# Decoder trunk layer: gated causal convolution, multiscale pooling, squared-ReLU feed-forward

A Trainium2 kernel in Tile, and a series of changes to it. Each change is traced through the code, then its result is given.

Activations stay transposed in SBUF: `xT` holds 16 blocks of 128 channels by `T` = 288 columns, of which 256 are prompt rows and 32 are sample rows. Each `gemm` takes weight blocks streamed from HBM, with weights and activations split into high and low float32r parts, and adds three products per block on TensorE, mostly into the two banks of an `acc` tile. VectorE and ScalarE evacuate the banks and, with GpSimd, compute the gate, the convolution, the pooling windows, the norms and the squared ReLU between the matrix products. PSUM is fully assigned: four banks to `acc`, two to the `cv` tag and two to the `ms` tag. The framework derives every semaphore from tile accesses, `tc.issue_after` adds issue order on one engine, and the last part forms the row scale of the final norm and multiplies `xT` by it before storing.

## The reference

~~~python
import jax, jax.numpy as jnp
from jax import lax
import numpy as np
D_MODEL = 2048
BATCH = 1
SEQ = 256
DEPTH = 1
DEC_BATCH = 8
DEC_SEQ = 4
PAST_LEN = 2048
PAGE_SIZE = 128
D_MIX = D_MODEL
D_CONV = D_MIX // 2
N_CONV_HEADS = 4
D_POOL = D_MIX - D_CONV
N_POOL_GROUPS = 4
POOL_GROUP_W = D_POOL // N_POOL_GROUPS
POOL_WINDOWS = (2, 4, 8, 16)
POOL_MAX = 16
CONV_W = 31
D_FF = 4 * D_MODEL
D_IN = 2 * D_CONV + D_POOL
EPS = 1e-6
kernel_name = "hymba_style_conformer_conv_multiscale_pool_decoder_step"
def rmsnorm(x, g):
    xf = x.astype(jnp.float32)
    y = xf * lax.rsqrt(jnp.mean(xf * xf, axis=-1, keepdims=True) + EPS)
    return (y * g.astype(jnp.float32)).astype(x.dtype)
def layernorm(x, g, b):
    xf = x.astype(jnp.float32)
    mu = jnp.mean(xf, axis=-1, keepdims=True)
    var = jnp.mean(jnp.square(xf - mu), axis=-1, keepdims=True)
    y = (xf - mu) * lax.rsqrt(var + EPS)
    return (y * g.astype(jnp.float32) + b.astype(jnp.float32)).astype(x.dtype)
def depthwise_causal_conv(u_ext, w, b):
    c = u_ext.shape[-1]
    y = lax.conv_general_dilated(
        u_ext, w[:, None, :].astype(u_ext.dtype), window_strides=(1,), padding="VALID",
        dimension_numbers=("NWC", "WIO", "NWC"), feature_group_count=c)
    return y + b
def multiscale_pool(z_ext, pos0):
    bsz, L, _ = z_ext.shape
    H = POOL_MAX - 1
    T = L - H
    zf = z_ext.astype(jnp.float32).reshape(bsz, L, N_POOL_GROUPS, POOL_GROUP_W)
    cs = jnp.concatenate([jnp.zeros_like(zf[:, :1]), jnp.cumsum(zf, axis=1)], axis=1)
    win = jnp.array(POOL_WINDOWS, dtype=jnp.int32)
    hi = H + 1 + jnp.arange(T, dtype=jnp.int32)
    lo = hi[:, None] - win[None, :]
    g_idx = jnp.arange(N_POOL_GROUPS)[None, :]
    s = cs[:, hi] - cs[:, lo, g_idx]
    pos = pos0 + jnp.arange(T, dtype=jnp.int32)
    cnt = jnp.minimum(win[None, :], pos[:, None] + 1).astype(jnp.float32)
    d = s / cnt[None, :, :, None] - zf[:, H:]
    return d.astype(z_ext.dtype)
def trunk_layer(x, hist_conv, hist_pool, pos0, norm1_g, w_in, b_in, conv_w, conv_b,
                ln_g, ln_b, pool_w, pool_scale, w_out, norm2_g, w_ff1, w_ff2):
    bsz, T, _ = x.shape
    h = rmsnorm(x, norm1_g)
    proj = jnp.einsum("btd,de->bte", h, w_in) + b_in
    a, gate, z = proj[..., :D_CONV], proj[..., D_CONV:2 * D_CONV], proj[..., 2 * D_CONV:]
    u = a * jax.nn.sigmoid(gate)
    u_ext = jnp.concatenate([hist_conv.astype(u.dtype), u], axis=1)
    c = jax.nn.silu(layernorm(depthwise_causal_conv(u_ext, conv_w, conv_b), ln_g, ln_b))
    z_ext = jnp.concatenate([hist_pool.astype(z.dtype), z], axis=1)
    d = multiscale_pool(z_ext, pos0)
    p = jnp.einsum("btgc,gce->btge", d, pool_w).reshape(bsz, T, D_POOL) * pool_scale
    mix = jnp.concatenate([c, p], axis=-1)
    x = x + jnp.einsum("btm,md->btd", mix, w_out)
    h2 = rmsnorm(x, norm2_g)
    f = jnp.square(jax.nn.relu(jnp.einsum("btd,df->btf", h2, w_ff1)))
    x = x + jnp.einsum("btf,fd->btd", f, w_ff2)
    return x, u_ext[:, -(CONV_W - 1):], z_ext[:, -(POOL_MAX - 1):]
def setup_inputs(seed: int = 0) -> dict:
    key = jax.random.key(seed)
    ks = jax.random.split(key, 20)
    n = jax.random.normal
    f32 = jnp.float32
    return {
        "x_prompt": n(ks[0], (BATCH, SEQ, D_MODEL), f32),
        "x_sample": n(ks[1], (DEC_BATCH, DEC_SEQ, D_MODEL), f32),
        "state_conv": 0.5 * n(ks[2], (DEPTH, DEC_BATCH, CONV_W - 1, D_CONV), f32),
        "state_pool": n(ks[3], (DEPTH, DEC_BATCH, POOL_MAX - 1, D_POOL), f32),
        "norm1_g": 1.0 + 0.02 * n(ks[4], (DEPTH, D_MODEL), f32),
        "w_in": n(ks[5], (DEPTH, D_MODEL, D_IN), f32) * D_MODEL ** -0.5,
        "b_in": 0.02 * n(ks[6], (DEPTH, D_IN), f32),
        "conv_w": n(ks[7], (DEPTH, CONV_W, D_CONV), f32) * CONV_W ** -0.5,
        "conv_b": 0.02 * n(ks[8], (DEPTH, D_CONV), f32),
        "ln_g": 1.0 + 0.02 * n(ks[9], (DEPTH, D_CONV), f32),
        "ln_b": 0.02 * n(ks[10], (DEPTH, D_CONV), f32),
        "pool_w": n(ks[11], (DEPTH, N_POOL_GROUPS, POOL_GROUP_W, POOL_GROUP_W), f32) * POOL_GROUP_W ** -0.5,
        "pool_scale": 1.0 + 0.1 * n(ks[12], (DEPTH, D_POOL), f32),
        "w_out": n(ks[13], (DEPTH, D_MIX, D_MODEL), f32) * D_MIX ** -0.5,
        "norm2_g": 1.0 + 0.02 * n(ks[14], (DEPTH, D_MODEL), f32),
        "w_ff1": n(ks[15], (DEPTH, D_MODEL, D_FF), f32) * D_MODEL ** -0.5,
        "w_ff2": n(ks[16], (DEPTH, D_FF, D_MODEL), f32) * D_FF ** -0.5,
        "norm_f": 1.0 + 0.02 * n(ks[17], (D_MODEL,), f32),
    }
def reference(x_prompt, x_sample, state_conv, state_pool, norm1_g, w_in, b_in, conv_w, conv_b,
              ln_g, ln_b, pool_w, pool_scale, w_out, norm2_g, w_ff1, w_ff2, norm_f):
    xp, xs = x_prompt, x_sample
    conv_p, pool_p, conv_s, pool_s = [], [], [], []
    zc = jnp.zeros((BATCH, CONV_W - 1, D_CONV), x_prompt.dtype)
    zp = jnp.zeros((BATCH, POOL_MAX - 1, D_POOL), x_prompt.dtype)
    for l in range(DEPTH):
        params = (norm1_g[l], w_in[l], b_in[l], conv_w[l], conv_b[l], ln_g[l], ln_b[l],
                  pool_w[l], pool_scale[l], w_out[l], norm2_g[l], w_ff1[l], w_ff2[l])
        xp, cp, pp = trunk_layer(xp, zc, zp, 0, *params)
        xs, cs_, ps_ = trunk_layer(xs, state_conv[l], state_pool[l], PAST_LEN, *params)
        conv_p.append(cp); pool_p.append(pp); conv_s.append(cs_); pool_s.append(ps_)
    y_prompt = rmsnorm(xp, norm_f)
    y_sample = rmsnorm(xs, norm_f)
    new_conv_prompt = jnp.stack(conv_p, axis=0)
    new_pool_prompt = jnp.stack(pool_p, axis=0)
    new_conv_sample = jnp.stack(conv_s, axis=0)
    new_pool_sample = jnp.stack(pool_s, axis=0)
    return (y_prompt, y_sample, new_conv_prompt, new_pool_prompt, new_conv_sample, new_pool_sample)
_drawn_inputs = setup_inputs
def setup_inputs(seed=0):
    import zlib
    import numpy as np
    out = dict(_drawn_inputs(seed))
    spreads = {}
    factors = {'conv_b': 3.792, 'ln_g': 6.448, 'ln_b': 7.948, 'norm2_g': 3.435, 'norm_f': 2.812}
    for name, (base, spread) in spreads.items():
        noise = np.random.default_rng([zlib.crc32(name.encode()), seed]).standard_normal(out[name].shape)
        drawn = base * np.exp(spread * noise) if base else spread * noise
        out[name] = __import__('jax').numpy.asarray(drawn.astype(out[name].dtype))
    for name, factor in factors.items():
        out[name] = (out[name] * factor).astype(out[name].dtype)
    return out
~~~

## The kernel

This version passes the check below.

~~~python
import itertools
from contextlib import ExitStack, contextmanager, nullcontext
import concourse.bass as bass
import concourse.tile as tile
from concourse import mybir
from concourse._compat import with_exitstack
from concourse.masks import make_identity
F32 = mybir.dt.float32
F32R = mybir.dt.float32r
AF = mybir.ActivationFunctionType
ALU = mybir.AluOpType
AX = mybir.AxisListType
PSUM = bass.MemoryType.PSUM
P = 128
D = 2048
SEQ = 256
NB, NS = 8, 4
T = SEQ + NB * NS
TB = T // 3
DC = DP = 1024
DFF = 8192
CW = 31
CH = CW - 1
PH = 15
POOL_MAX = 16
EPS = 1e-6
KT = D // P
N8 = DC // P
WINDOWS = (2, 4, 8, 16)
FCH = 2048
US = CH + NS
UO = CH + SEQ
UL = UO + NB * US
ZS = PH + NS
ZO = PH + SEQ
ZL = ZO + NB * ZS
LATER = 1000000
GROUPS = (3, 2, 1, 0)
SEQUENCE = [(_s[0], int(_s[1])) for _s in "c0 c1 c2 c3 c4 p3 c5 p2 P3 c6 p1 P2 p0 P1 c7 P0".split()]
def weight_blocks():
    yield "pool_w", 0, (0, P)
    for kind, i in SEQUENCE:
        if kind != "P":
            cols = (i * P, DC + i * P) if kind == "c" else (2 * DC + 2 * i * P, 2 * DC + (2 * i + 1) * P)
            for r in range(0, D, 1024):
                yield "w_in", r, cols
    for r in (DC, 0):
        for c in range(0, D, 256):
            yield "w_out", r, (c, c + P)
    for ch in range(0, DFF, FCH):
        for c in range(ch, ch + FCH, 256):
            for r in range(0, D, 1024):
                yield "w_ff1", r, (c, c + P)
        for c in range(0, D, 256):
            for r in range(ch, ch + FCH, 1024):
                yield "w_ff2", r, (c, c + P)
TURN = "110100" * 4 + "01" * 6 + "1100" * 3
WAYS = {"c2": "GVGV", "c3": "GDGG", "c4": "GDGD", "p3": "GDDG", "c5": "GDGD", "c": "GGGV", "p": "GVVG", "w0": "VV", "w": "GG", "ff": "VV"}
VEC = (("norm1_g", 16), ("b_in", 24), ("conv_b", 8), ("ln_g", 8), ("ln_b", 8), ("pool_scale", 8), ("norm2_g", 16), ("norm_f", 16))
OFF, NV = {}, 0
for _k, _n in VEC:
    OFF[_k] = NV
    NV += _n
NG = VEC[0][1]
CWO = NV
NV += N8 * CW
@with_exitstack
def trunk_kernel(ctx: ExitStack, tc: tile.TileContext, io):
    nc = tc.nc
    const = ctx.enter_context(tc.tile_pool(name="const", bufs=1))
    rowp = ctx.enter_context(tc.tile_pool(name="rowp", bufs=2))
    wraw = ctx.enter_context(tc.tile_pool(name="wraw", bufs=6))
    wspl = ctx.enter_context(tc.tile_pool(name="wspl", bufs=5))
    actp = ctx.enter_context(tc.tile_pool(name="actp", bufs=8))
    tmpp = ctx.enter_context(tc.tile_pool(name="tmpp", bufs=8))
    prdp = ctx.enter_context(tc.tile_pool(name="prdp", bufs=2))
    acc = ctx.enter_context(tc.tile_pool(name="acc", bufs=2, space=PSUM))
    cvp = ctx.enter_context(tc.tile_pool(name="cvp", bufs=2, space=PSUM))
    msp = ctx.enter_context(tc.tile_pool(name="msp", bufs=1, space=PSUM))
    seen = {}
    def nm(s):
        seen[s] = seen.get(s, 0) + 1
        return f"{s}{seen[s]}"
    @contextmanager
    def later(by=LATER):
        tc.cur_priority += by
        yield
        tc.cur_priority -= by
    def row(name):
        return rowp.tile([P, T], F32, name=nm(name), tag="row")
    def rows(t):
        return t[:, 1:3, :], t[:, 0:4:3, :]
    def act2(name, **kw):
        return rows(actp.tile([P, 4, T], F32R, name=nm(name), **(kw or {"tag": "act"})))
    def tmp(name, n=T, tag="tmp", bufs=2):
        return tmpp.tile([P, n], F32, name=nm(name), tag=tag, bufs=bufs)
    def ms(name):
        return msp.tile([P, 2, 512], F32, name=nm(name), tag="ms")
    def f32(t):
        return t.bitcast(F32)
    def both(r):
        return r[:, None, :T].to_broadcast([P, 2, T])
    def windows(ap, n):
        (step, parts), (far, groups), (near, size) = ap.ap
        return bass.AP(ap.tensor, ap.offset, [[step, parts], [far, groups], [near, size - n + 1], [near, n]])
    def samples(ap, n):
        return ap.rearrange("p (b t) -> p b t", t=n)
    vec = const.tile([P, NV], F32, name="vec")
    xT = const.tile([P, KT, T], F32, name="xT")
    u_all = const.tile([P, N8, UL], F32, name="u_all")
    zp = ctx.enter_context(tc.tile_pool(name="zp", bufs=1))
    z_all = zp.tile([P, N8, ZL], F32, name="z_all", tag="z")
    def v(key, j):
        return vec[:, OFF[key] + j : OFF[key] + j + 1]
    def raw_tile():
        return wraw.tile([P, 4, 256], F32, name=nm("wr"), tag="wr")
    blocks = iter(range(5, io["w"].shape[0]))
    def load():
        src, raw = io["w"][next(blocks)], []
        for h in range(2):
            raw.append((raw_tile(), src[:, 4 * h : 4 * h + 4, :]))
            nc.sync.dma_start(*raw[-1])
        return raw
    def load_pool(g):
        raw, src = raw_tile(), io["w"][0]
        nc.sync.dma_start(raw[:, 0:2, :], src[:, 2 * g : 2 * g + 2, :])
        return raw
    raws = []
    def by_pair(t):
        return t[:].rearrange("p (i k) c -> p i k c", i=2)
    def first_weights(k, queue, blocks):
        src = io["w"][1 + k // 8 : 4 + k // 8 : 2].rearrange("b p k c -> p b k c")
        queue.dma_start(raws[k // 2][:, blocks], src[:, blocks, k % 8 : k % 8 + 2, :])
    def first_load(k):
        raws.append(by_pair(raw_tile()))
        nc.sync.dma_start(xT[:, k : k + 2, :], io["xT"][:, k : k + 2, :])
        if k:
            first_weights(k, nc.sync, slice(0, 2))
        else:
            first_weights(k, nc.scalar, slice(0, 1))
            first_weights(k, nc.sync, slice(1, 2))
    nc.sync.dma_start(vec[:, 0:NG], io["vec"][:, 0:NG])
    for k in range(0, 12, 2):
        first_load(k)
    ones = const.tile([P, P], F32, name="ones")
    nc.vector.memset(ones, 1.0 / DC)
    few = const.tile([P, 1], F32, name="few")
    def load_table(func, src):
        return nc.scalar.activation(few[: src.shape[0], :], src, func)
    load_table(AF.Sqrt, ones[:, 0:1])
    warm = ms("warm")
    for j in range(9):
        nc.tensor.matmul(warm[:, 0, 0:P], ones, ones, start=True, stop=True)
    ident = const.tile([TB, TB], F32, name="ident", padded_shape=[TB, TB + 40])
    make_identity(nc, ident)
    rcnt = const.tile([P, 2 * POOL_MAX - 3], F32, name="rcnt")
    for w in WINDOWS:
        for t in range(w - 1):
            nc.gpsimd.memset(rcnt[:, w - 2 + t : w - 1 + t], w / (t + 1))
    nc.gpsimd.memset(u_all[:, :, 0:CH], 0.0)
    means = const.tile([P, P], F32R, name="means")
    nc.vector.tensor_scalar(means, ones, DC / D, None, op0=ALU.mult)
    cst = const.tile([P, 32], F32, name="cst")
    unit = const.tile([P, P], F32R, name="unit")
    eps, mean_d = cst[:, 0:1], cst[:, 1:2]
    nc.vector.memset(eps, EPS)
    nc.vector.memset(mean_d, 1.0 / D)
    def inverse_root(mean, half, y):
        nc.scalar.activation(y, mean, AF.Abs_reciprocal_sqrt, bias=eps[: y.shape[0], :])
        nc.vector.scalar_tensor_tensor(out=half, in0=y, scalar=-0.5, in1=y, op0=ALU.mult, op1=ALU.mult)
        nc.vector.scalar_tensor_tensor(out=half, in0=mean, scalar=EPS, in1=half, op0=ALU.add, op1=ALU.mult)
        nc.vector.scalar_tensor_tensor(out=y, in0=half, scalar=1.5, in1=y, op0=ALU.add, op1=ALU.mult)
    def rsqrt_sums(parts, scale, after=None):
        pq = ms("pt")
        pt = pq[:, 0, :]
        for n, t in enumerate(parts):
            for j in range(3):
                last = mm(pt[:TB, j : j + 1], t[:, j * TB : (j + 1) * TB], ones[:, 0:1], start=n + j == 0, stop=n == len(parts) - 1 and j == 2)
        st = const.tile([TB, 12], F32, name=nm("st"))
        s = [st[:, 3 * j : 3 * j + 3] for j in range(4)]
        nc.vector.tensor_scalar(s[0], pt[:TB, 0:3], scale * DC, EPS, op0=ALU.mult, op1=ALU.add)
        nc.scalar.activation(s[1], s[0], AF.Sqrt)
        if after is not None:
            load_table(after, s[1][:, 0:1])
        nc.vector.reciprocal(s[2], s[1])
        nc.vector.tensor_tensor(s[3], s[2], s[2], op=ALU.mult)
        nc.vector.scalar_tensor_tensor(out=s[3], in0=s[3], scalar=-0.5, in1=s[0], op0=ALU.mult, op1=ALU.mult)
        nc.vector.scalar_tensor_tensor(out=s[2], in0=s[3], scalar=1.5, in1=s[2], op0=ALU.add, op1=ALU.mult)
        return s[2], pq[:, 1, :T], last
    def spread(sums):
        s, pr, _ = sums
        for j in range(3):
            last = mm(pr[:, j * TB : (j + 1) * TB], s[:, j : j + 1].to_broadcast([TB, P]), ident, start=j == 0, stop=j == 2)
        return pr, last
    turns = {}
    def split_part(raw, src, hi, lo, way):
        nc.scalar.copy(hi, raw)
        if way == "D":
            nc.scalar.activation(lo, f32(hi), AF.Copy, scale=-1.0)
            nc.gpsimd.dma_start(lo, src, accum_op=ALU.add)
        elif way == "V":
            nc.vector.tensor_tensor(lo, raw, f32(hi), op=ALU.subtract)
        else:
            for j in range(0, raw.shape[1], 2):
                nc.gpsimd.tensor_tensor(lo[:, j : j + 2, :], raw[:, j : j + 2, :], f32(hi[:, j : j + 2, :]), op=ALU.subtract)
    def spl():
        return [wspl.tile([P, 4, 256], F32R, name=nm("w" + part), tag="w" + part) for part in ("hi", "lo")]
    def columns(hi, lo, k, m):
        return hi[:, k, m * P : (m + 1) * P], lo[:, k, m * P : (m + 1) * P]
    def split(halves, stage="ff"):
        parts = []
        for raw, src in halves:
            turns[stage] = turns.get(stage, -1) + 1
            parts.append(spl())
            ways = WAYS.get(stage) or WAYS[stage[0]]
            split_part(raw, src, *parts[-1], ways[turns[stage] % len(ways)])
        return lambda k, m: columns(*parts[k // 4], k % 4, m)
    chain = []
    def mm(*args, **kw):
        with tc.issue_after(chain[-1]) if chain else nullcontext():
            last = nc.tensor.matmul(*args, **kw)
        if chain:
            chain[0] = last.ins
        return last
    def gemm(banks, rhs, added=None, m_outer=False, between={}, classes="", by_part=False):
        n = len(rhs)
        gets = ready.pop(0)
        todo, begins = [], {}
        if by_part:
            for k in range(0, n, 2):
                sets = [range(len(banks))] if k else [range(2), range(2, len(banks))]
                for last, ms_ in enumerate(sets, 1 - len(sets)):
                    for part, (w, x) in enumerate(((0, 0), (1, 0), (0, 1))):
                        if last == 0:
                            begins[len(todo)] = (k, None, k + 1)[part]
                        todo += [(k + (1 - d if x else d), m, w, x) for m in ms_ for d in range(2)]
        else:
            pairs = [(k, m) for k in range(0, n, 2) for m in range(len(banks))]
            if m_outer:
                pairs.sort(key=lambda km: km[1])
            for k, m in pairs:
                if m == 0:
                    begins[len(todo)] = k
                todo += [(k + d, m, w, x) for d, w, x in ((0, 0, 0), (1, 0, 0), (0, 1, 0), (1, 1, 0), (1, 0, 1), (0, 0, 1))]
        head = todo[: len(classes)]
        for j, c in enumerate(classes):
            todo[j] = next(p for p in head if (p[0] + p[3]) % 2 == int(c))
            head.remove(todo[j])
        if added:
            at = next(j for j, p in enumerate(todo) if p[1] == 1)
            todo[at:at] = [(n, 1, None, x) for x in range(2)]
        ends = {m: [f(j for j, p in enumerate(todo) if p[1] == m) for f in (min, max)] for m in range(len(banks))}
        ahead = None
        for j, (k, m, w, x) in enumerate(todo):
            if begins.get(j) in between:
                ahead = between[begins[j]]()
            with tc.issue_after(ahead.ins) if ahead is not None and not chain else nullcontext():
                last = mm(banks[m][:, :T], unit if w is None else gets[k // 8](k % 8, m)[w], added[x] if w is None else rhs[k][x], start=j == ends[m][0], stop=j == ends[m][1])
        ready.extend(itertools.islice(weights, 1))
        return last.ins
    def bank2():
        return acc.tile([P, 2, 512], F32, name=nm("ac"), tag="ac")
    def each(bk):
        return [bk[:, m, :] for m in range(2)]
    def halves(x2):
        return [(x2[0][:, m, :], x2[1][:, m, :]) for m in range(2)]
    hx, firsts = [], []
    def first_split(k0):
        firsts.append([by_pair(t) for t in spl()])
        raw, hi, lo = raws[k0 // 2], *firsts[k0 // 2]
        blocks = [slice(i, i + 1) for i in range(2)] if k0 < 4 else [slice(0, 2)]
        hx.extend(halves(act2("hx")))
        nc.scalar.copy(hi[:, blocks[0]], raw[:, blocks[0]])
        for k in range(k0, k0 + 2):
            if k == 0:
                nc.vector.tensor_scalar(hx[k][0], xT[:, k, :], v("norm1_g", k), None, op0=ALU.mult)
            else:
                nc.scalar.activation(hx[k][0], xT[:, k, :], AF.Copy, scale=v("norm1_g", k))
        for b in blocks[1:]:
            nc.scalar.copy(hi[:, b], raw[:, b])
        for b in blocks:
            nc.vector.tensor_tensor(lo[:, b], raw[:, b], f32(hi[:, b]), op=ALU.subtract)
        for k in (k0 + 1, k0):
            hh, hl = hx[k]
            nc.vector.scalar_tensor_tensor(out=hl, in0=xT[:, k, :], scalar=v("norm1_g", k), in1=f32(hh), op0=ALU.mult, op1=ALU.subtract)
    for k in range(0, KT, 2):
        if k >= 12:
            first_load(k)
        first_split(k)
    nc.sync.dma_start(vec[:, NG:NV], io["vec"][:, NG:NV])
    korder = [2 * g + m for g in GROUPS for m in range(2)]
    def pool_weights(g):
        raw, (hi, lo) = load_pool(g), spl()
        split_part(raw[:, 0:2, :], None, hi[:, 0:2, :], lo[:, 0:2, :], "V")
        return lambda k, m: columns(hi, lo, k, m)
    def weight_groups():
        yield [lambda k, m, h=h: [t[:, m // 2, k % 2, m % 2 * P : (m % 2 + 1) * P] for t in firsts[4 * h + k // 2]] for h in range(2)]
        for kind, i in SEQUENCE[2:]:
            yield [pool_weights(i)] if kind == "P" else [split(load(), f"{kind}{i}") for _ in range(2)]
        for j in range(8):
            get = split(load(), f"w{j}")
            yield [lambda k, m, get=get: get(korder[k], m)]
        for _ in range(8):
            yield [split(load())]
        for _ in range(2 * DFF // 256):
            yield [split(load()) for _ in range(2)]
    weights = weight_groups()
    ready = [next(weights)]
    scratch = z_all[:].rearrange("p k t -> p (k t)")[:, 0 : 5 * 2 * T].rearrange("p (n k t) -> p n k t", n=5, t=T)
    tot = [scratch[:, 0], scratch[:, 1]]
    def squares():
        nc.scalar.copy(scratch[:, :, :, 0:1], f32(firsts[2][0])[:, 1, 1, 0:10].rearrange("p (n k t) -> p n k t", n=5, t=1))
        for q in range(8):
            xq = xT[:, 2 * q : 2 * q + 2, :]
            a = q // 4
            dst = scratch[:, 2 + q % 3] if q % 4 else tot[a]
            nc.scalar.activation(dst, xq, AF.Square)
            if q % 4:
                nc.vector.tensor_tensor(tot[a], tot[a], dst, op=ALU.add)
        nc.vector.tensor_tensor(tot[0], tot[0], tot[1], op=ALU.add)
        nc.vector.tensor_tensor(tot[0][:, 0, :], tot[0][:, 0, :], tot[0][:, 1, :], op=ALU.add)
        return [tot[0][:, 0, :]]
    rb = row("rb")
    cs, pcs = [], []
    sum_c = tmpp.tile([P, 2, T], F32, name="sum_c", tag="ag2", bufs=2)
    def history(i):
        nc.sync.dma_start(u_all[:, i, UO:UL], io["hist_c"][:, i, :])
    def conv_products(i, **kw):
        history(i)
        banks = each(bank2())
        gemm(banks, hx, **kw)
        return banks
    def conv_pair(i, banks):
        up = u_all[:, i, 0:UO]
        us = samples(u_all[:, i, UO:UL], US)
        ta, gate = [b[:, :T] for b in banks]
        for b in (gate, ta):
            nc.vector.tensor_tensor(b, b, rb, op=ALU.mult)
        tg = tmpp.tile([P, 2, T], F32, name=nm("tg"), tag="ag", bufs=2)[:, 0, :]
        nc.scalar.activation(tg, gate, AF.Sigmoid, bias=v("b_in", 8 + i))
        for out, a, b in ((up[:, CH:UO], ta[:, :SEQ], tg[:, :SEQ]), (us[:, :, CH:US], samples(ta[:, SEQ:T], NS), samples(tg[:, SEQ:T], NS))):
            nc.vector.scalar_tensor_tensor(out=out, in0=a, scalar=v("b_in", i), in1=b, op0=ALU.add, op1=ALU.mult)
        if i % 2 == 0:
            cs.append(actp.tile([P, 2, T], F32, name=nm("c"), tag="c", bufs=4))
        c = cs[i // 2][:, i % 2, :]
        with later():
            if i % 2 == 0:
                pcs.append(cvp.tile([P, 2, SEQ], F32, name=nm("pc"), tag="cv"))
            pc = pcs[i // 2][:, i % 2, :]
            cwv = vec[:, CWO + i * CW : CWO + (i + 1) * CW]
            nc.scalar.activation(pc, up[:, 0:SEQ], AF.Identity, bias=v("conv_b", i), scale=cwv[:, 0:1])
            for w in range(1, CW):
                dst = pc if w < CW - 1 else c[:, 0:SEQ]
                nc.vector.scalar_tensor_tensor(out=dst, in0=up[:, w : w + SEQ], scalar=cwv[:, w : w + 1], in1=pc, op0=ALU.mult, op1=ALU.add)
            prd = prdp.tile([P, NB, NS, CW + 1], F32, name=nm("prd"), tag="prd")
            nc.scalar.activation(prd[:, :, :, CW], ones[:, 0 : NB * NS].rearrange("p (b t) -> p b t", t=NS), AF.Identity, bias=v("conv_b", i), scale=0.0)
            nc.gpsimd.tensor_tensor(prd[:, :, :, 0:CW], windows(us, CW), cwv[:, None, None, :].to_broadcast([P, NB, NS, CW]), op=ALU.mult)
            cso = c[:, SEQ:T]
            nc.vector.tensor_reduce(samples(cso, NS), prd, axis=AX.X, op=ALU.add)
            if i % 2 and 1 < i < N8 - 1:
                for m in range(2):
                    nc.gpsimd.tensor_tensor(sum_c[:, m, :], (cs[0] if i == 3 else sum_c)[:, m, :], cs[i // 2][:, m, :], op=ALU.add)
            if i == N8 - 2:
                for part in (sum_c[:, 1, :], c):
                    nc.gpsimd.tensor_tensor(sum_c[:, 0, :], sum_c[:, 0, :], part, op=ALU.add)
    dd = {}
    def pool_group(g):
        nc.sync.dma_start(z_all[:, 2 * g : 2 * g + 2, ZO:ZL], io["hist_p"][:, 2 * g : 2 * g + 2, :])
        bk = bank2()
        gemm(each(bk), hx)
        z = z_all[:, 2 * g : 2 * g + 2, :]
        tz = tmpp.tile([P, 2, T], F32, name=nm("tz"), tag="ag", bufs=2)
        nc.vector.tensor_tensor(tz, bk[:, :, :T], both(rb), op=ALU.mult)
        for m in range(2):
            b_in = v("b_in", 16 + 2 * g + m)
            nc.scalar.activation(z[:, m, PH:ZO], tz[:, m, 0:SEQ], AF.Identity, bias=b_in)
            nc.scalar.activation(samples(z[:, m, ZO:ZL], ZS)[:, :, PH:ZS], samples(tz[:, m, SEQ:T], NS), AF.Identity, bias=b_in)
        s, w = z, 1
        while w < WINDOWS[g]:
            s2 = tmpp.tile([P, 2, ZL], F32, name=nm("s"), tag="s", bufs=2)
            for m in range(2):
                nc.gpsimd.tensor_tensor(s2[:, m, 2 * w - 1 :], s[:, m, 2 * w - 1 :], s[:, m, w - 1 : ZL - w], op=ALU.add)
            s, w = s2, 2 * w
        d = tmpp.tile([P, 2, T], F32, name=nm("d"), tag="ag2", bufs=2)
        first_sums = s[:, :, PH : PH + w - 1]
        nc.gpsimd.tensor_tensor(first_sums, first_sums, rcnt[:, None, w - 2 : 2 * w - 3].to_broadcast([P, 2, w - 1]), op=ALU.mult)
        nc.vector.scalar_tensor_tensor(out=d[:, :, 0:SEQ], in0=s[:, :, PH:ZO], scalar=1.0 / w, in1=z[:, :, PH:ZO], op0=ALU.mult, op1=ALU.subtract)
        news = [x[:, :, ZO:ZL].rearrange("p m (b t) -> p m b t", t=ZS)[:, :, :, PH:] for x in (s, z)]
        nc.gpsimd.tensor_scalar(news[0], news[0], 1.0 / w, None, op0=ALU.mult)
        nc.gpsimd.tensor_tensor(d[:, :, SEQ:T].rearrange("p m (b t) -> p m b t", t=NS), news[0], news[1], op=ALU.subtract)
        dh, dl = act2("dx", tag="p", bufs=4)
        nc.scalar.copy(dh, d)
        nc.vector.tensor_tensor(dl, d, f32(dh), op=ALU.subtract)
        dd[g] = dh, dl
    mixp = {}
    def pool_products(g):
        bk = ms("pp")
        gemm(each(bk), halves(dd[g]))
        for m, (mh, ml) in enumerate(halves(dd[g])):
            i = 2 * g + m
            nc.scalar.activation(mh, bk[:, m, :T], AF.Copy, scale=v("pool_scale", i))
            nc.vector.scalar_tensor_tensor(out=ml, in0=bk[:, m, :T], scalar=v("pool_scale", i), in1=f32(mh), op0=ALU.mult, op1=ALU.subtract)
            mixp[i] = (mh, ml)
    for i in range(2):
        history(i)
    diag = []
    pair0 = each(bank2())
    pair1 = [cvp.tile([P, 512], F32, name=nm("ac"), tag="cv") for m in range(2)]
    def first_sums():
        diag.append(rsqrt_sums(squares(), 1.0 / D, AF.Sigmoid))
        return diag[0][2]
    def first_rows():
        pr, last = spread(diag[0])
        nc.scalar.copy(rb, pr)
        return last
    chain.append(gemm(pair0 + pair1, hx, between={15: first_sums}, classes="01" * 18 + TURN, by_part=True))
    third = conv_products(2, between={2: first_rows}, classes="01" * 9 + TURN)
    nc.gpsimd.memset(z_all[:, :, 0:PH], 0.0)
    conv_pair(0, pair0)
    conv_pair(1, pair1)
    conv_pair(2, third)
    for kind, i in SEQUENCE[3:]:
        if (kind, i) == ("P", 1):
            chain.clear()
        if kind == "c":
            conv_pair(i, conv_products(i, classes=TURN if i == 5 else ""))
        elif kind == "p":
            pool_group(i)
        else:
            pool_products(i)
    load_table(AF.Sqrt, f32(mixp[1][0])[:, 0:1])
    with later(2 * LATER):
        nc.sync.dma_start(io["u_out"], u_all[:, :, UO - CH : UL])
        nc.sync.dma_start(io["z_out"], z_all[:, :, ZO - PH : ZL])
    norm = {}
    def ln_mean():
        norm["mean"] = ms("pmean")[:, 0, :T]
        mm(norm["mean"], ones, sum_c[:, 0, :], start=True, stop=False)
        return mm(norm["mean"], ones, cs[-1][:, 1, :], start=False, stop=True)
    def ln_sums():
        ssc = None
        for c in cs:
            nc.vector.tensor_tensor(c, c, norm["mean"][:, None, :].to_broadcast([P, 2, T]), op=ALU.subtract)
            q = tmpp.tile([P, 2, T], F32, name=nm("q2"), tag="ag" if ssc is None else "ag2", bufs=2)
            nc.scalar.activation(q, c, AF.Square)
            if ssc is None:
                ssc = q
            else:
                nc.vector.tensor_tensor(ssc, ssc, q, op=ALU.add)
        nc.vector.tensor_tensor(ssc[:, 0, :], ssc[:, 0, :], ssc[:, 1, :], op=ALU.add)
        norm["sums"] = rsqrt_sums([ssc[:, 0, :]], 1.0 / DC, AF.Silu)
        return norm["sums"][2]
    def ln_rows():
        norm["rows"], last = spread(norm["sums"])
        return last
    BETWEEN = {5: {4: ln_mean}, 6: {6: ln_sums}, 7: {2: ln_rows}}
    behind = nullcontext()
    for g in range(8):
        bk = bank2()
        with behind:
            last = gemm(each(bk), [mixp[k] for k in korder], between=BETWEEN.get(g, {}), classes=TURN if g == 2 else "")
        behind = tc.issue_after(last) if g > 3 else nullcontext()
        x2 = xT[:, 2 * g : 2 * g + 2, :]
        nc.vector.tensor_tensor(x2, x2, bk[:, :, :T], op=ALU.add)
    mixc = []
    for j, c in enumerate(cs):
        n = tmpp.tile([P, 2, T], F32, name=nm("n"), tag="ag", bufs=2)
        nc.vector.tensor_tensor(n, c, norm["rows"][:, None, :].to_broadcast([P, 2, T]), op=ALU.mult)
        for m in range(2):
            i = 2 * j + m
            nc.scalar.activation(n[:, m, :], n[:, m, :], AF.Silu, bias=v("ln_b", i), scale=v("ln_g", i))
        mh, ml = act2("mx")
        nc.scalar.copy(mh, n)
        nc.vector.tensor_tensor(ml, n, f32(mh), op=ALU.subtract)
        mixc += halves((mh, ml))
    x1 = []
    ss2 = row("ss2")
    last = None
    for g in range(8):
        bk = bank2()
        last = gemm(each(bk), mixc, classes=TURN if g == 2 else "")
        x2 = xT[:, 2 * g : 2 * g + 2, :]
        nc.vector.tensor_tensor(x2, x2, bk[:, :, :T], op=ALU.add)
        if g < 4:
            a2 = halves(act2("ax", tag="p", bufs=4))
        elif g < 6:
            if g == 4:
                ax45 = zp.tile([P, N8 * ZL], F32R, name="ax45", tag="z")
                ax45 = ax45[:, 32 : 32 + 8 * T].rearrange("p (g r t) -> p g r t", g=2, r=4)
            a2 = halves(rows(ax45[:, g - 4]))
        else:
            a2 = []
            for m in range(2):
                t2 = actp.tile([P, 2, T], F32R, name=nm("ax"), tag="c", bufs=4)
                a2.append((t2[:, 1 - m, :], t2[:, m, :]))
        for m, (ah, al) in enumerate(a2):
            k = 2 * g + m
            xk = xT[:, k, :]
            nc.scalar.activation(ah, xk, AF.Copy, scale=v("norm2_g", k))
            nc.vector.scalar_tensor_tensor(out=al, in0=xk, scalar=v("norm2_g", k), in1=f32(ah), op0=ALU.mult, op1=ALU.subtract)
            x1.append((ah, al))
            if k == 0:
                nc.scalar.activation(ss2, xk, AF.Square)
            else:
                q2 = tmp("q")
                nc.scalar.activation(q2, xk, AF.Square)
                nc.gpsimd.tensor_tensor(ss2, ss2, q2, op=ALU.add)
    rows2 = []
    def second_rows():
        hl = actp.tile([P, 4, T], F32R, name="hl", tag="act")
        hi, lo = hl[:, 1, :], hl[:, 0, :]
        nc.scalar.copy(hi, ss2)
        nc.vector.tensor_tensor(lo, ss2, f32(hi), op=ALU.subtract)
        bk, r2 = ms("mean2"), row("r2")
        mean = bk[:, 0, :T]
        mm(mean, means, hi, start=True, stop=False)
        last = mm(mean, means, lo, start=False, stop=True)
        inverse_root(mean, tmp("q"), r2)
        rows2.append(r2)
        return last
    for ch in range(DFF // FCH):
        fx, done = [], []
        if ch == 1:
            whole = tmp("q")[:, 0:P]
            make_identity(nc, whole)
            nc.scalar.copy(unit, whole)
        for g in range(FCH // 256):
            bk = bank2()
            gemm(each(bk), x1, between={2: second_rows} if ch == 0 and g == 1 else {}, classes="01" * 6 + TURN if ch == 0 and g == 1 else "")
            if ch == 0 and g == 2:
                chain.clear()
            done.append(bk)
            if ch or g:
                for bk in done:
                    t = tmpp.tile([P, 2, T], F32, name=nm("t"), tag="ag", bufs=2)
                    nc.vector.scalar_tensor_tensor(out=t, in0=bk[:, :, :T], scalar=0.0, in1=both(rows2[0]), op0=ALU.max, op1=ALU.mult)
                    f = tmpp.tile([P, 2, T], F32, name=nm("f"), tag="ag2", bufs=2)
                    nc.scalar.activation(f, t, AF.Square)
                    fh, fl = act2("fx")
                    nc.scalar.copy(fh, f)
                    nc.vector.tensor_tensor(fl, f, f32(fh), op=ALU.subtract)
                    fx += halves((fh, fl))
                done = []
        last = ch == DFF // FCH - 1
        for g in range(8):
            bk = bank2()
            banks = each(bk)
            if last and g == 7:
                banks[1] = bank2()[:, 1, :]
                xh, xl = (t[:, 0, :] for t in act2("xx", tag="p", bufs=4))
                nc.scalar.copy(xh, xT[:, KT - 1, :])
                nc.vector.tensor_tensor(xl, xT[:, KT - 1, :], f32(xh), op=ALU.subtract)
            gemm(banks, fx, added=(xh, xl) if last and g == 7 else None, m_outer=last and g == 7)
            for m in range(2):
                k = 2 * g + m
                xk = xT[:, k, :]
                if last and k == KT - 1:
                    qf = tmp("q")
                    nc.scalar.activation(qf, banks[m][:, :T], AF.Square)
                    nc.vector.tensor_scalar(xk, banks[m][:, :T], v("norm_f", k), None, op0=ALU.mult)
                elif last:
                    nc.vector.tensor_tensor(xk, xk, banks[m][:, :T], op=ALU.add)
                    if k == 0:
                        ssf = row("ssf")
                        nc.scalar.activation(ssf, xk, AF.Square)
                    else:
                        qf = tmp("q")
                        nc.scalar.activation(qf, xk, AF.Square)
                        nc.vector.tensor_tensor(ssf, ssf, qf, op=ALU.add)
                    nc.scalar.activation(xk, xk, AF.Copy, scale=v("norm_f", k))
                elif m:
                    x2 = xT[:, 2 * g : 2 * g + 2, :]
                    nc.vector.tensor_tensor(x2, x2, bk[:, :, :T], op=ALU.add)
    ends, again = ms("ends"), cvp.tile([P, 512], F32, name="again", tag="cv")[:, :T]
    sums_f, rows_f = ends[:TB, 0, 0:3], ends[:, 1, :T]
    idle = cvp.tile([P, 512], F32, name="idle", tag="cv")
    for n, (part, busy) in enumerate(((ssf, 0), (qf, 3))):
        for j in range(3):
            last = nc.tensor.matmul(sums_f[:, j : j + 1], part[:, j * TB : (j + 1) * TB], mean_d[:, 0:1], start=n + j == 0, stop=n == 1 and j == 2)
        with tc.issue_after(last.ins):
            for j in range(busy):
                nc.tensor.matmul(idle[:, 0:P], ones, ones, start=True, stop=True)
    half, s_f = [cst[:TB, 2 + 3 * j : 5 + 3 * j] for j in range(2)]
    inverse_root(sums_f, half, s_f)
    for spread_f in (rows_f, again):
        for j in range(3):
            nc.tensor.matmul(spread_f[:, j * TB : (j + 1) * TB], s_f[:, j : j + 1].to_broadcast([TB, P]), ident, start=j == 0, stop=j == 2)
    rf = row("rf")
    queues = (nc.sync, nc.scalar)
    def finish(eng, r, pieces):
        for j, (k0, n) in enumerate(pieces):
            xk = xT[:, k0 : k0 + n, :]
            eng.tensor_tensor(xk, xk, r[:, None, :].to_broadcast([P, n, T]), op=ALU.mult)
            queues[j % 2].dma_start(io["yT"][:, k0 : k0 + n, :], xk)
    finish(nc.vector, rows_f, ((0, 1), (1, 1), (2, 2), (4, 2), (6, 3), (9, 3)))
    nc.scalar.copy(rf, again)
    finish(nc.gpsimd, rf, [(k, 1) for k in range(12, KT)])
def kernel(**inputs):
    import numpy as np
    import concourse.bacc as _bacc
    import concourse.tile as _tile
    from concourse import mybir as _mybir
    from concourse.bass_utils import run_bass_kernel_spmd as _run
    a = {k: np.asarray(x) for k, x in inputs.items()}
    def cols(x):
        return x.reshape(-1, P).T
    def history(x, room):
        h = x.shape[1]
        x = np.pad(x, ((0, 0), (0, NS), (0, 0))).reshape(NB, room, N8, P)
        return x.transpose(3, 2, 0, 1).reshape(P, N8, NB * room)
    def block(name, row, cols):
        w = a[name].reshape(-1, a[name].shape[-1])[row : row + 1024]
        w = np.concatenate([w[:, c : c + P] for c in cols], axis=1)
        return w.reshape(8, P, 256).transpose(1, 0, 2)
    conv_w = a["conv_w"][0].reshape(CW, N8, P).transpose(2, 1, 0).reshape(P, N8 * CW)
    x = np.concatenate([a["x_prompt"].reshape(SEQ, D), a["x_sample"].reshape(NB * NS, D)])
    arrays = {
        "vec": np.concatenate([cols(a[k].reshape(-1)) for k, _ in VEC] + [conv_w], axis=1),
        "xT": x.T.reshape(KT, P, T).transpose(1, 0, 2),
        "hist_c": history(a["state_conv"][0], US),
        "hist_p": history(a["state_pool"][0], ZS),
        "w": np.stack([block(*b) for b in weight_blocks()]),
    }
    arrays = {f"in_{k}": np.ascontiguousarray(x) for k, x in arrays.items()}
    outs = {"yT": (P, KT, T), "u_out": (P, N8, UL - UO + CH), "z_out": (P, N8, ZL - ZO + PH)}
    nc = _bacc.Bacc("TRN2", target_bir_lowering=False, num_devices=1)
    io = {k[3:]: nc.dram_tensor(k, x.shape, _mybir.dt.from_np(x.dtype), kind="ExternalInput").ap() for k, x in arrays.items()}
    for k, shape in outs.items():
        io[k] = nc.dram_tensor(f"out_{k}", shape, F32, kind="ExternalOutput").ap()
    with _tile.TileContext(nc, schedule_with_timeline_sim=True) as tc:
        trunk_kernel(tc, io)
    r = _run(nc, [arrays], core_ids=[0]).results[0]
    y = r["out_yT"].transpose(1, 0, 2).reshape(D, T).T
    def state(x, h):
        x = x.transpose(2, 1, 0).reshape(-1, N8 * P)
        return x[None, None, :h], x[h:].reshape(1, NB, h + NS, N8 * P)[:, :, NS:]
    cp, cs = state(r["out_u_out"], CH)
    pp, ps = state(r["out_z_out"], PH)
    return tuple(np.ascontiguousarray(o) for o in (y[:SEQ].reshape(1, SEQ, D), y[SEQ:].reshape(NB, NS, D), cp, pp, cs, ps))
~~~

## The check

Each version is built for the chip and then run in the instruction-level simulator with its race detector on. The run must end, and the outputs must be finite and agree with the reference within bounds. A version can fail by a data race (a PSUM bank conflict among them), a semaphore race, a deadlock, NaN or inf, wrong values, a read of memory that it has not written, or a refusal by the build. The simulator fills memory that was never written with NaN and refuses most reads of bytes that still belong to an earlier tile. Tile gives a tile its slot at its first write; tiles of one tag take their slots in the order in which the code first writes them, while other ready work may be reordered; a deadlock over slots is found when the kernel is built.

## Change 1, to the kernel above

~~~diff
--- before.py
+++ after.py
@@ -574,7 +574,7 @@
     ends, again = ms("ends"), cvp.tile([P, 512], F32, name="again", tag="cv")[:, :T]
     sums_f, rows_f = ends[:TB, 0, 0:3], ends[:, 1, :T]
     idle = cvp.tile([P, 512], F32, name="idle", tag="cv")
-    for n, (part, busy) in enumerate(((ssf, 0), (qf, 3))):
+    for n, (part, busy) in enumerate(((ssf, 3), (qf, 4))):
         for j in range(3):
             last = nc.tensor.matmul(sums_f[:, j : j + 1], part[:, j * TB : (j + 1) * TB], mean_d[:, 0:1], start=n + j == 0, stop=n == 1 and j == 2)
         with tc.issue_after(last.ins):
~~~

The change raises the number of filler matmuls into `idle` from zero to three after the `ssf` column sums and from three to four after the `qf` sums. Two things are to be checked: whether the sums accumulating in `sums_f` are untouched by `start=True` matmuls into `idle` between its two parts, and whether `idle` and `again` can both obtain their `cv` slots in first-write order.

`sums_f` is `ends[:TB, 0, 0:3]`, bank 0 of the `ms` tile, and only the matmul with `n + j == 0` starts there. Columns 1 and 2 then find cleared bits and overwrite, and the `qf` pass adds. The three fillers now between the passes start into `idle[:, 0:P]`, and `idle` is a `cv` tile of 512 fp32 values, one 2 KiB bank of its own. The Trainium skill's PSUM page states that a starting matmul clears bits only in the bank that holds its output, so the three columns keep their bits and partial sums.

`cvp` has `bufs=2`. In code order `idle` is written first, by the first filler after the `ssf` pass, and `again` later, in the second `spread_f` turn. The two earlier holders are `pcs[2]` and `pcs[3]`, whose last accesses are convolution steps that read neither tile. `idle` takes one slot and `again` the other, so neither waits for the other. `tc.issue_after(last.ins)` puts fillers behind a column sum, and no column sum reads `idle`.

Verdict: it passes the check.

Result: the version passed the check.

## Change 2, to the kernel above

This one passes the check and is taken as given; some later changes start from it.

~~~diff
--- before.py
+++ after.py
@@ -35,6 +35,7 @@
 ZO = PH + SEQ
 ZL = ZO + NB * ZS
 LATER = 1000000
+HALVES = (slice(0, T // 2), slice(T // 2, T))
 GROUPS = (3, 2, 1, 0)
 SEQUENCE = [(_s[0], int(_s[1])) for _s in "c0 c1 c2 c3 c4 p3 c5 p2 P3 c6 p1 P2 p0 P1 c7 P0".split()]
 def weight_blocks():
~~~

## Change 3, on top of change 2

~~~diff
--- before.py
+++ after.py
@@ -161,16 +161,16 @@
     nc.gpsimd.memset(u_all[:, :, 0:CH], 0.0)
     means = const.tile([P, P], F32R, name="means")
     nc.vector.tensor_scalar(means, ones, DC / D, None, op0=ALU.mult)
-    cst = const.tile([P, 32], F32, name="cst")
-    unit = const.tile([P, P], F32R, name="unit")
-    eps, mean_d = cst[:, 0:1], cst[:, 1:2]
+    eps = const.tile([P, 32], F32, name="cst")[:, 0:1]
     nc.vector.memset(eps, EPS)
+    mean_d = const.tile([P, P], F32, name="mean_d")
     nc.vector.memset(mean_d, 1.0 / D)
     def inverse_root(mean, half, y):
-        nc.scalar.activation(y, mean, AF.Abs_reciprocal_sqrt, bias=eps[: y.shape[0], :])
+        root = nc.scalar.activation(y, mean, AF.Abs_reciprocal_sqrt, bias=eps)
         nc.vector.scalar_tensor_tensor(out=half, in0=y, scalar=-0.5, in1=y, op0=ALU.mult, op1=ALU.mult)
         nc.vector.scalar_tensor_tensor(out=half, in0=mean, scalar=EPS, in1=half, op0=ALU.add, op1=ALU.mult)
         nc.vector.scalar_tensor_tensor(out=y, in0=half, scalar=1.5, in1=y, op0=ALU.add, op1=ALU.mult)
+        return root
     def rsqrt_sums(parts, scale, after=None):
         pq = ms("pt")
         pt = pq[:, 0, :]
@@ -223,7 +223,7 @@
         if chain:
             chain[0] = last.ins
         return last
-    def gemm(banks, rhs, added=None, m_outer=False, between={}, classes="", by_part=False):
+    def gemm(banks, rhs, m_outer=False, between={}, classes="", by_part=False):
         n = len(rhs)
         gets = ready.pop(0)
         todo, begins = [], {}
@@ -247,16 +247,13 @@
         for j, c in enumerate(classes):
             todo[j] = next(p for p in head if (p[0] + p[3]) % 2 == int(c))
             head.remove(todo[j])
-        if added:
-            at = next(j for j, p in enumerate(todo) if p[1] == 1)
-            todo[at:at] = [(n, 1, None, x) for x in range(2)]
         ends = {m: [f(j for j, p in enumerate(todo) if p[1] == m) for f in (min, max)] for m in range(len(banks))}
         ahead = None
         for j, (k, m, w, x) in enumerate(todo):
             if begins.get(j) in between:
                 ahead = between[begins[j]]()
             with tc.issue_after(ahead.ins) if ahead is not None and not chain else nullcontext():
-                last = mm(banks[m][:, :T], unit if w is None else gets[k // 8](k % 8, m)[w], added[x] if w is None else rhs[k][x], start=j == ends[m][0], stop=j == ends[m][1])
+                last = mm(banks[m][:, :T], gets[k // 8](k % 8, m)[w], rhs[k][x], start=j == ends[m][0], stop=j == ends[m][1])
         ready.extend(itertools.islice(weights, 1))
         return last.ins
     def bank2():
@@ -521,10 +518,6 @@
         return last
     for ch in range(DFF // FCH):
         fx, done = [], []
-        if ch == 1:
-            whole = tmp("q")[:, 0:P]
-            make_identity(nc, whole)
-            nc.scalar.copy(unit, whole)
         for g in range(FCH // 256):
             bk = bank2()
             gemm(each(bk), x1, between={2: second_rows} if ch == 0 and g == 1 else {}, classes="01" * 6 + TURN if ch == 0 and g == 1 else "")
@@ -548,18 +541,11 @@
             banks = each(bk)
             if last and g == 7:
                 banks[1] = bank2()[:, 1, :]
-                xh, xl = (t[:, 0, :] for t in act2("xx", tag="p", bufs=4))
-                nc.scalar.copy(xh, xT[:, KT - 1, :])
-                nc.vector.tensor_tensor(xl, xT[:, KT - 1, :], f32(xh), op=ALU.subtract)
-            gemm(banks, fx, added=(xh, xl) if last and g == 7 else None, m_outer=last and g == 7)
+            gemm(banks, fx, m_outer=last and g == 7)
             for m in range(2):
                 k = 2 * g + m
                 xk = xT[:, k, :]
-                if last and k == KT - 1:
-                    qf = tmp("q")
-                    nc.scalar.activation(qf, banks[m][:, :T], AF.Square)
-                    nc.vector.tensor_scalar(xk, banks[m][:, :T], v("norm_f", k), None, op0=ALU.mult)
-                elif last:
+                if last:
                     nc.vector.tensor_tensor(xk, xk, banks[m][:, :T], op=ALU.add)
                     if k == 0:
                         ssf = row("ssf")
@@ -572,30 +558,23 @@
                 elif m:
                     x2 = xT[:, 2 * g : 2 * g + 2, :]
                     nc.vector.tensor_tensor(x2, x2, bk[:, :, :T], op=ALU.add)
-    ends, again = ms("ends"), cvp.tile([P, 512], F32, name="again", tag="cv")[:, :T]
-    sums_f, rows_f = ends[:TB, 0, 0:3], ends[:, 1, :T]
-    idle = cvp.tile([P, 512], F32, name="idle", tag="cv")
-    for n, (part, busy) in enumerate(((ssf, 0), (qf, 3))):
-        for j in range(3):
-            last = nc.tensor.matmul(sums_f[:, j : j + 1], part[:, j * TB : (j + 1) * TB], mean_d[:, 0:1], start=n + j == 0, stop=n == 1 and j == 2)
-        with tc.issue_after(last.ins):
-            for j in range(busy):
-                nc.tensor.matmul(idle[:, 0:P], ones, ones, start=True, stop=True)
-    half, s_f = [cst[:TB, 2 + 3 * j : 5 + 3 * j] for j in range(2)]
-    inverse_root(sums_f, half, s_f)
-    for spread_f in (rows_f, again):
-        for j in range(3):
-            nc.tensor.matmul(spread_f[:, j * TB : (j + 1) * TB], s_f[:, j : j + 1].to_broadcast([TB, P]), ident, start=j == 0, stop=j == 2)
-    rf = row("rf")
+    ends, rf, step = ms("ends"), row("rf"), tmp("q")
+    for n, h in enumerate(HALVES):
+        total = ends[:, n, h]
+        for part in (ssf, qf):
+            nc.tensor.matmul(total, mean_d, part[:, h], start=part is ssf, stop=part is qf)
+    for n, h in enumerate(HALVES):
+        root = inverse_root(ends[:, n, h], step[:, h], rf[:, h])
+    with tc.issue_after(root.ins):
+        nc.scalar.activation(xT[:, KT - 1, :], xT[:, KT - 1, :], AF.Copy, scale=v("norm_f", KT - 1))
     queues = (nc.sync, nc.scalar)
-    def finish(eng, r, pieces):
+    def finish(eng, pieces):
         for j, (k0, n) in enumerate(pieces):
             xk = xT[:, k0 : k0 + n, :]
-            eng.tensor_tensor(xk, xk, r[:, None, :].to_broadcast([P, n, T]), op=ALU.mult)
+            eng.tensor_tensor(xk, xk, rf[:, None, :].to_broadcast([P, n, T]), op=ALU.mult)
             queues[j % 2].dma_start(io["yT"][:, k0 : k0 + n, :], xk)
-    finish(nc.vector, rows_f, ((0, 1), (1, 1), (2, 2), (4, 2), (6, 3), (9, 3)))
-    nc.scalar.copy(rf, again)
-    finish(nc.gpsimd, rf, [(k, 1) for k in range(12, KT)])
+    finish(nc.vector, ((0, 1), (1, 1), (2, 1), (3, 1), (4, 2), (6, 3), (9, 3)))
+    finish(nc.gpsimd, [(k, 1) for k in range(12, KT)])
 def kernel(**inputs):
     import numpy as np
     import concourse.bacc as _bacc
~~~

The change drops the `added` path of `gemm`, sends the last block through the common `last` branch, and computes the final norm on full partitions in `HALVES`. Two things are to be checked: whether `ssf` and `qf` together count each block's squares exactly once in `total`, and whether `xT[:, KT - 1, :]` is multiplied by `norm_f` exactly once.

In the common branch `k == 0` writes `ssf`, and each `k` from 1 to 15 runs `nc.vector.tensor_tensor(ssf, ssf, qf, op=ALU.add)`, so `ssf` holds the squares of all 16 blocks. After the loop `qf` still names the tile of `k == 15`. `for part in (ssf, qf):` accumulates both into `total`, so blocks 0 to 14 count once and block 15 counts twice. With equal shares the mean is 17/16 of its value, and `rf` shrinks by the square root of 16/17, about 3 per cent, for every channel.

The same branch ends with `nc.scalar.activation(xk, xk, AF.Copy, scale=v("norm_f", k))`, which now also runs at `k == 15`. Under `with tc.issue_after(root.ins):` the block is scaled by `v("norm_f", KT - 1)` a second time, and `finish` reads that result.

`setup_inputs` multiplies `norm_f`, drawn near 1, by 2.812. Channels 1920 to 2047 therefore come out almost three times too large in both `y` outputs. Both faults are legal instructions that reach the same outputs; the double scaling gives the largest error.

Verdict: it gives wrong values.

Result: the version gave wrong values.

~~~text
output 0 (1, 256, 2048): relative error 4.487e-01 (under 2e-2 is asked for); farthest at (0, 129, 1923): -34.4959602355957 for -12.836910247802734
output 1 (8, 4, 2048): relative error 4.469e-01 (under 2e-2 is asked for); farthest at (6, 3, 1994): -30.743988037109375 for -10.939311981201172
output 2 (1, 1, 30, 1024): relative error 9.228e-07 (under 2e-2 is asked for); farthest at (0, 0, 4, 426): -2.6963136196136475 for -2.696319341659546
output 3 (1, 1, 15, 1024): relative error 8.313e-07 (under 2e-2 is asked for); farthest at (0, 0, 2, 225): -2.6266512870788574 for -2.626657724380493
output 4 (1, 8, 30, 1024): relative error 2.079e-07 (under 2e-2 is asked for); farthest at (0, 0, 29, 643): -1.8827677965164185 for -1.8827707767486572
[cut]
~~~

## Change 4, on top of change 2

~~~diff
--- before.py
+++ after.py
@@ -161,16 +161,16 @@
     nc.gpsimd.memset(u_all[:, :, 0:CH], 0.0)
     means = const.tile([P, P], F32R, name="means")
     nc.vector.tensor_scalar(means, ones, DC / D, None, op0=ALU.mult)
-    cst = const.tile([P, 32], F32, name="cst")
-    unit = const.tile([P, P], F32R, name="unit")
-    eps, mean_d = cst[:, 0:1], cst[:, 1:2]
+    eps = const.tile([P, 1], F32, name="eps")
     nc.vector.memset(eps, EPS)
+    mean_d = const.tile([P, P], F32, name="mean_d")
     nc.vector.memset(mean_d, 1.0 / D)
     def inverse_root(mean, half, y):
-        nc.scalar.activation(y, mean, AF.Abs_reciprocal_sqrt, bias=eps[: y.shape[0], :])
+        root = nc.scalar.activation(y, mean, AF.Abs_reciprocal_sqrt, bias=eps)
         nc.vector.scalar_tensor_tensor(out=half, in0=y, scalar=-0.5, in1=y, op0=ALU.mult, op1=ALU.mult)
         nc.vector.scalar_tensor_tensor(out=half, in0=mean, scalar=EPS, in1=half, op0=ALU.add, op1=ALU.mult)
         nc.vector.scalar_tensor_tensor(out=y, in0=half, scalar=1.5, in1=y, op0=ALU.add, op1=ALU.mult)
+        return root
     def rsqrt_sums(parts, scale, after=None):
         pq = ms("pt")
         pt = pq[:, 0, :]
@@ -223,7 +223,7 @@
         if chain:
             chain[0] = last.ins
         return last
-    def gemm(banks, rhs, added=None, m_outer=False, between={}, classes="", by_part=False):
+    def gemm(banks, rhs, m_outer=False, between={}, classes="", by_part=False):
         n = len(rhs)
         gets = ready.pop(0)
         todo, begins = [], {}
@@ -247,16 +247,13 @@
         for j, c in enumerate(classes):
             todo[j] = next(p for p in head if (p[0] + p[3]) % 2 == int(c))
             head.remove(todo[j])
-        if added:
-            at = next(j for j, p in enumerate(todo) if p[1] == 1)
-            todo[at:at] = [(n, 1, None, x) for x in range(2)]
         ends = {m: [f(j for j, p in enumerate(todo) if p[1] == m) for f in (min, max)] for m in range(len(banks))}
         ahead = None
         for j, (k, m, w, x) in enumerate(todo):
             if begins.get(j) in between:
                 ahead = between[begins[j]]()
             with tc.issue_after(ahead.ins) if ahead is not None and not chain else nullcontext():
-                last = mm(banks[m][:, :T], unit if w is None else gets[k // 8](k % 8, m)[w], added[x] if w is None else rhs[k][x], start=j == ends[m][0], stop=j == ends[m][1])
+                last = mm(banks[m][:, :T], gets[k // 8](k % 8, m)[w], rhs[k][x], start=j == ends[m][0], stop=j == ends[m][1])
         ready.extend(itertools.islice(weights, 1))
         return last.ins
     def bank2():
@@ -521,10 +518,6 @@
         return last
     for ch in range(DFF // FCH):
         fx, done = [], []
-        if ch == 1:
-            whole = tmp("q")[:, 0:P]
-            make_identity(nc, whole)
-            nc.scalar.copy(unit, whole)
         for g in range(FCH // 256):
             bk = bank2()
             gemm(each(bk), x1, between={2: second_rows} if ch == 0 and g == 1 else {}, classes="01" * 6 + TURN if ch == 0 and g == 1 else "")
@@ -548,17 +541,16 @@
             banks = each(bk)
             if last and g == 7:
                 banks[1] = bank2()[:, 1, :]
-                xh, xl = (t[:, 0, :] for t in act2("xx", tag="p", bufs=4))
-                nc.scalar.copy(xh, xT[:, KT - 1, :])
-                nc.vector.tensor_tensor(xl, xT[:, KT - 1, :], f32(xh), op=ALU.subtract)
-            gemm(banks, fx, added=(xh, xl) if last and g == 7 else None, m_outer=last and g == 7)
+            gemm(banks, fx, m_outer=last and g == 7)
             for m in range(2):
                 k = 2 * g + m
                 xk = xT[:, k, :]
                 if last and k == KT - 1:
                     qf = tmp("q")
-                    nc.scalar.activation(qf, banks[m][:, :T], AF.Square)
-                    nc.vector.tensor_scalar(xk, banks[m][:, :T], v("norm_f", k), None, op0=ALU.mult)
+                    for h in HALVES:
+                        nc.vector.tensor_tensor(xk[:, h], xk[:, h], banks[m][:, h], op=ALU.add)
+                    for h in HALVES:
+                        nc.scalar.activation(qf[:, h], xk[:, h], AF.Square)
                 elif last:
                     nc.vector.tensor_tensor(xk, xk, banks[m][:, :T], op=ALU.add)
                     if k == 0:
@@ -572,30 +564,22 @@
                 elif m:
                     x2 = xT[:, 2 * g : 2 * g + 2, :]
                     nc.vector.tensor_tensor(x2, x2, bk[:, :, :T], op=ALU.add)
-    ends, again = ms("ends"), cvp.tile([P, 512], F32, name="again", tag="cv")[:, :T]
-    sums_f, rows_f = ends[:TB, 0, 0:3], ends[:, 1, :T]
-    idle = cvp.tile([P, 512], F32, name="idle", tag="cv")
-    for n, (part, busy) in enumerate(((ssf, 0), (qf, 3))):
-        for j in range(3):
-            last = nc.tensor.matmul(sums_f[:, j : j + 1], part[:, j * TB : (j + 1) * TB], mean_d[:, 0:1], start=n + j == 0, stop=n == 1 and j == 2)
-        with tc.issue_after(last.ins):
-            for j in range(busy):
-                nc.tensor.matmul(idle[:, 0:P], ones, ones, start=True, stop=True)
-    half, s_f = [cst[:TB, 2 + 3 * j : 5 + 3 * j] for j in range(2)]
-    inverse_root(sums_f, half, s_f)
-    for spread_f in (rows_f, again):
-        for j in range(3):
-            nc.tensor.matmul(spread_f[:, j * TB : (j + 1) * TB], s_f[:, j : j + 1].to_broadcast([TB, P]), ident, start=j == 0, stop=j == 2)
-    rf = row("rf")
+    ends, rf, step = ms("ends"), row("rf"), tmp("q")
+    for n, h in enumerate(HALVES):
+        total = ends[:, n, h]
+        for part in (ssf, qf):
+            nc.tensor.matmul(total, mean_d, part[:, h], start=part is ssf, stop=part is qf)
+    for n, h in enumerate(HALVES):
+        inverse_root(ends[:, n, h], step[:, h], rf[:, h])
+    nc.scalar.activation(xT[:, KT - 1, :], xT[:, KT - 1, :], AF.Copy, scale=v("norm_f", KT - 1))
     queues = (nc.sync, nc.scalar)
-    def finish(eng, r, pieces):
+    def finish(eng, pieces):
         for j, (k0, n) in enumerate(pieces):
             xk = xT[:, k0 : k0 + n, :]
-            eng.tensor_tensor(xk, xk, r[:, None, :].to_broadcast([P, n, T]), op=ALU.mult)
+            eng.tensor_tensor(xk, xk, rf[:, None, :].to_broadcast([P, n, T]), op=ALU.mult)
             queues[j % 2].dma_start(io["yT"][:, k0 : k0 + n, :], xk)
-    finish(nc.vector, rows_f, ((0, 1), (1, 1), (2, 2), (4, 2), (6, 3), (9, 3)))
-    nc.scalar.copy(rf, again)
-    finish(nc.gpsimd, rf, [(k, 1) for k in range(12, KT)])
+    finish(nc.vector, ((0, 1), (1, 1), (2, 1), (3, 1), (4, 2), (6, 3), (9, 3)))
+    finish(nc.gpsimd, [(k, 1) for k in range(12, KT)])
 def kernel(**inputs):
     import numpy as np
     import concourse.bacc as _bacc
~~~

The change removes the `added` matmuls, adds the last residual in `HALVES`, and computes the final row scale `rf` from full-partition sums. Two things are to be checked: whether each half's `ssf` and `qf` matmuls form one complete accumulation in its bank of `ends`, and whether the `norm_f` scaling of `xT[:, KT - 1, :]` falls after its squares and before `finish`.

`HALVES` is columns 0 to 143 and 144 to 287, and `ends` is two 512-column banks, so `total` lies in bank 0 for the first half and bank 1 for the second. In each bank the `ssf` matmul has `start` true and the `qf` matmul has `stop` true, with the same 144 output columns on 128 partitions; no other matmul starts in that bank. `mean_d` is a full 128 by 128 tile of 1/D, so every partition receives the column mean. `ssf` gathers blocks 0 to 14, because the `k == KT - 1` branch has no add into it, and `qf` holds block 15. Each bank gets one complete sum.

In that branch the adds write `xk[:, h]`, the squares read it, and no `norm_f` line appears. After the loop one ScalarE `AF.Copy` scales `xT[:, KT - 1, :]` in place. It overwrites what the squares read, so it waits for them. GpSimd's piece `(15, 1)` in `finish` reads what it writes, so it waits for the scaling. The pieces cover blocks 0 to 11 and 12 to 15, each once.

Verdict: it passes the check.

Result: the version passed the check.

## Change 5, on top of change 4

~~~diff
--- before.py
+++ after.py
@@ -166,11 +166,10 @@
     mean_d = const.tile([P, P], F32, name="mean_d")
     nc.vector.memset(mean_d, 1.0 / D)
     def inverse_root(mean, half, y):
-        root = nc.scalar.activation(y, mean, AF.Abs_reciprocal_sqrt, bias=eps)
+        nc.scalar.activation(y, mean, AF.Abs_reciprocal_sqrt, bias=eps)
         nc.vector.scalar_tensor_tensor(out=half, in0=y, scalar=-0.5, in1=y, op0=ALU.mult, op1=ALU.mult)
         nc.vector.scalar_tensor_tensor(out=half, in0=mean, scalar=EPS, in1=half, op0=ALU.add, op1=ALU.mult)
         nc.vector.scalar_tensor_tensor(out=y, in0=half, scalar=1.5, in1=y, op0=ALU.add, op1=ALU.mult)
-        return root
     def rsqrt_sums(parts, scale, after=None):
         pq = ms("pt")
         pt = pq[:, 0, :]
@@ -510,10 +509,10 @@
         nc.scalar.copy(hi, ss2)
         nc.vector.tensor_tensor(lo, ss2, f32(hi), op=ALU.subtract)
         bk, r2 = ms("mean2"), row("r2")
-        mean = bk[:, 0, :T]
+        mean, root = bk[:, 0, :T], bk[:, 1, :T]
         mm(mean, means, hi, start=True, stop=False)
         last = mm(mean, means, lo, start=False, stop=True)
-        inverse_root(mean, tmp("q"), r2)
+        inverse_root(mean, root, r2)
         rows2.append(r2)
         return last
     for ch in range(DFF // FCH):
@@ -564,7 +563,7 @@
                 elif m:
                     x2 = xT[:, 2 * g : 2 * g + 2, :]
                     nc.vector.tensor_tensor(x2, x2, bk[:, :, :T], op=ALU.add)
-    ends, rf, step = ms("ends"), row("rf"), tmp("q")
+    ends, rf, step = ms("ends"), row("rf"), tmp("step")
     for n, h in enumerate(HALVES):
         total = ends[:, n, h]
         for part in (ssf, qf):
~~~

The change drops the return value of `inverse_root`, passes `bk[:, 1, :T]` as `half` in `second_rows`, and renames the final scratch tile to `step`. Two things are to be checked: whether every `scalar_tensor_tensor` in `inverse_root` has at most one tensor input from PSUM in that call, and whether `step` obtains a `tmp` slot while `qf` is live.

`bk` comes from `ms("mean2")`, and `msp` is opened with `space=PSUM`, so `mean` in bank 0 and `root` in bank 1 are both PSUM; `r2` is in SBUF. The call `inverse_root(mean, root, r2)` makes `half` the PSUM bank and `y` the SBUF row. The first `scalar_tensor_tensor` reads `y` twice and only writes `half`, which is allowed. The second has `in0=mean` and `in1=half`, two tensor inputs from PSUM; `EPS` is an immediate, and separate banks change nothing.

The Trainium skill's PSUM page allows a VectorE instruction one tensor input from PSUM and states that a chip reads the second as zeros. `half` would become zero and `y` 1.5 times itself, a wrong row scale. The build refuses the instruction when `gemm` calls `second_rows` at `ch == 0 and g == 1`.

`step` is traced later. It shares tag `tmp` with `bufs=2`, and only `qf` is live beside it, so it has a slot. Both calls of `inverse_root` discard its value, so the dropped return is harmless.

Verdict: the build refuses it.

Result: the version was refused by the build.

~~~text
AssertionError: scalar_tensor_tensor: in0 and in1 cannot both be in PSUM; an instruction reads at most one non-scalar input from PSUM (copy one to SBUF first)
  line 522, in trunk_kernel: gemm(each(bk), x1, between={2: second_rows} if ch == 0 and g == 1 else {}, classes="01" * 6 + TURN if ch == 0 and g == 1 else "")
  line 253, in gemm: ahead = between[begins[j]]()
  line 515, in second_rows: inverse_root(mean, root, r2)
  line 171, in inverse_root: nc.vector.scalar_tensor_tensor(out=half, in0=mean, scalar=EPS, in1=half, op0=ALU.add, op1=ALU.mult)
~~~
